# A change to a kernel

A Trainium2 kernel in raw Bass. Each change is traced through the code before it is run; then its result is given, and at the end why.

## The inputs

From the reference program:

~~~python
D_MODEL = 1024
BATCH = 1
SEQ = 256
DEPTH = 4
CTX_LEN = 256
GRID_W = 64
N_MIXERS = 3
EPS = 1e-6
NA_HEADS = 16
NA_HEAD_DIM = D_MODEL // NA_HEADS
NA_KH = 8
NA_KW = 16
NA_SCALE = NA_HEAD_DIM ** -0.5
RET_HEADS = 4
RET_QK_DIM = D_MODEL // RET_HEADS
RET_V_DIM = 2 * D_MODEL // RET_HEADS
RET_CHUNK = 128
ROPE_BASE = 10000.0
CONV_WIDTH = 31
FFN_HIDDEN = 2816
FFN_CONV_WIDTH = 3
N_NA_LAYERS = (DEPTH + 2) // 3
N_RET_LAYERS = (DEPTH + 1) // 3
N_CONV_LAYERS = DEPTH // 3
kernel_name = 'hybrid_na_retnet_conformer_dit'
F32 = jnp.float32
_drawn_inputs = setup_inputs
def setup_inputs(seed: int = 0) -> dict:
    key = jax.random.key(seed)
    ks = iter(jax.random.split(key, 48))
    D = D_MODEL
    def nrm(shape, scale):
        return jax.random.normal(next(ks), shape, F32) * scale
    base_logit = jnp.log(jnp.power(2.0, 5.0 + jnp.arange(RET_HEADS, dtype=F32)) - 1.0)
    return {
        'x': nrm((BATCH, SEQ, D), 1.0),
        'c': nrm((BATCH, D), 1.0),
        'ctx': nrm((BATCH, CTX_LEN, D), 1.0),
        'c_ctx': nrm((D,), 1.0),
        'ada_w': nrm((DEPTH, D, 6 * D), D ** -0.5),
        'ada_b': nrm((DEPTH, 6 * D), 0.02),
        'norm_mix': 1.0 + nrm((DEPTH, D), 0.1),
        'norm_ffn': 1.0 + nrm((DEPTH, D), 0.1),
        'na_w_qkv': nrm((N_NA_LAYERS, D, 3 * D), D ** -0.5),
        'na_w_o': nrm((N_NA_LAYERS, D, D), D ** -0.5),
        'na_q_gain': 1.0 + nrm((N_NA_LAYERS, NA_HEAD_DIM), 0.1),
        'na_k_gain': 1.0 + nrm((N_NA_LAYERS, NA_HEAD_DIM), 0.1),
        'na_rpb': nrm((N_NA_LAYERS, NA_HEADS, 2 * NA_KH - 1, 2 * NA_KW - 1), 0.1),
        'ret_w_q': nrm((N_RET_LAYERS, D, RET_HEADS * RET_QK_DIM), D ** -0.5),
        'ret_w_k': nrm((N_RET_LAYERS, D, RET_HEADS * RET_QK_DIM), D ** -0.5),
        'ret_w_v': nrm((N_RET_LAYERS, D, RET_HEADS * RET_V_DIM), D ** -0.5),
        'ret_w_g': nrm((N_RET_LAYERS, D, RET_HEADS * RET_V_DIM), D ** -0.5),
        'ret_w_o': nrm((N_RET_LAYERS, RET_HEADS * RET_V_DIM, D), (RET_HEADS * RET_V_DIM) ** -0.5),
        'ret_gn_gain': 1.0 + nrm((N_RET_LAYERS, RET_HEADS * RET_V_DIM), 0.1),
        'ret_decay_logit': base_logit + nrm((N_RET_LAYERS, 2, RET_HEADS), 0.1),
        'cv_w_pw1': nrm((N_CONV_LAYERS, D, 2 * D), D ** -0.5),
        'cv_b_pw1': nrm((N_CONV_LAYERS, 2 * D), 0.02),
        'cv_w_dw': nrm((N_CONV_LAYERS, CONV_WIDTH, D), CONV_WIDTH ** -0.5),
        'cv_b_dw': nrm((N_CONV_LAYERS, D), 0.02),
        'cv_ln_g': 1.0 + nrm((N_CONV_LAYERS, D), 0.1),
        'cv_ln_b': nrm((N_CONV_LAYERS, D), 0.02),
        'cv_w_pw2': nrm((N_CONV_LAYERS, D, D), D ** -0.5),
        'cv_b_pw2': nrm((N_CONV_LAYERS, D), 0.02),
        'ffn_w_up': nrm((DEPTH, D, 2 * FFN_HIDDEN), D ** -0.5),
        'ffn_w_dw': nrm((DEPTH, FFN_CONV_WIDTH, FFN_HIDDEN), FFN_CONV_WIDTH ** -0.5),
        'ffn_b_dw': nrm((DEPTH, FFN_HIDDEN), 0.02),
        'ffn_w_down': nrm((DEPTH, FFN_HIDDEN, D), FFN_HIDDEN ** -0.5),
    }
def setup_inputs(seed=0):
    import zlib
    import numpy as np
    out = dict(_drawn_inputs(seed))
    spreads = {}
    factors = {'na_q_gain': 4.091,
     'na_k_gain': 4.361,
     'na_rpb': 8.0,
     'cv_b_pw1': 8.0,
     'cv_b_dw': 8.0,
     'cv_ln_b': 8.0,
     'cv_b_pw2': 6.909,
     'ffn_b_dw': 3.375}
    for name, (base, spread) in spreads.items():
        noise = np.random.default_rng([zlib.crc32(name.encode()), seed]).standard_normal(out[name].shape)
        drawn = base * np.exp(spread * noise) if base else spread * noise
        out[name] = __import__('jax').numpy.asarray(drawn.astype(out[name].dtype))
    for name, factor in factors.items():
        out[name] = (out[name] * factor).astype(out[name].dtype)
    return out
~~~

## The kernel

This version passes the check below. Parts that the changes do not touch are left out, as marked.

~~~python
from contextlib import ExitStack
import numpy as np
import concourse.bass as bass
from concourse import mybir
F32 = mybir.dt.float32
F32R = mybir.dt.float32r
ALU = mybir.AluOpType
ACT = mybir.ActivationFunctionType
AX = mybir.AxisListType.X
P = 128
D = 1024
C = D // P
CTX = 256
SEQ = 256
T = CTX + SEQ
TB = T // P
DEPTH = 4
GRID_W = 64
EPS = 1e-6
ALL = slice(0, T)
CT = slice(0, CTX)
XT = slice(CTX, T)
NA_HEADS = 16
NA_HD = D // NA_HEADS
# ... lines 25 to 29 left out
RET_HEADS = 4
RET_QK = D // RET_HEADS
RET_V = 2 * D // RET_HEADS
# ... lines 33 to 39 stand in the diff
SLOTS = 4
LEAD = 3
GROUP = 8 * P
ADA_SLICES = 6 * D // 512
TILE_AT, ADA_AT = (0, 2, 5, 7), (1, 3, 4, 6)
FAR = 1e30
# ... lines 46 to 53 left out
def plan():
    group, tile, ready = 0, 0, 0
    layers = []
    for layer in range(DEPTH):
# ... lines 58 to 102 left out
def build(nc, x, ada_first, weights, ada_in, ada_bias, gain, na_gain, rpb, na_mask, rope, decay, dist, gn_gain,
# ... lines 104 to 106 left out
    with ctx:
        def sb(name, shape, dt=F32):
            return ctx.enter_context(nc.sbuf_tensor(name, shape, dt))
        def sem(name):
            return ctx.enter_context(nc.semaphore(name))
        X = sb("X", [P, C, T])
        Hhi = sb("Hhi", [P, C, T], F32R)
        Hlo = sb("Hlo", [P, C, T], F32R)
# ... lines 115 to 118 left out
        hb = sb("hb", [P, 2, T])
        total = sb("total", [P, T])
        square = sb("square", [P, 2, T])
        root = sb("root", [P, T])
        last_square = root
        rstd = sb("rstd", [P, T])
        rows = sb("rows", [4, 512])
        mod = sb("mod", [P, 2, 6 * C, 2])
        scale = sb("scale", [P, 2, C, 2])
        cfull = sb("cfull", [P, C, 2])
        csilu = sb("csilu", [P, C, 2])
        cparts = sb("cparts", [P, C, 4], F32R)
        bias_ada = sb("bias_ada", [P, DEPTH, 6 * C])
        gains = sb("gains", [P, DEPTH, 2, C])
        qk_gain = sb("qk_gain", [P, 2, 2])
        mask = sb("mask", [P, GRID_W])
        cos_sin = sb("cos_sin", [P, 2, SEQ])
        logit = sb("logit", [P, 2 * RET_HEADS])
        small = sb("small", [P, 3, 2 * RET_HEADS])
        log_gamma = sb("log_gamma", [P, 2 * RET_HEADS])
        gn = sb("gn", [P, RET_VC])
        cvb = sb("cvb", [P, 6, C])
        cvf = sb("cvf", [P, C, CONV_W])
        fff = sb("fff", [P, DEPTH, FC, 4])
        one = sb("one", [P, P])
        one_head = sb("one_head", [P, P])
        ident = sb("ident", [P, P])
        picker = sb("picker", [4, 2])
# ... lines 147 to 153 left out
        def region(*tensors):
            with ExitStack() as stack:
                return [stack.enter_context(nc.sbuf_tensor(n, s, dt)) for n, s, dt in tensors]
# ... lines 157 to 162 left out
        _, rel_in = region(("na_qk", [P, 2 * C * T], F32), ("rel_in", [P, NA_HEADS * 6, GRID_W], F32))
        _, na_sq, na_root = region(("na_skip", [P, 2 * C * T + 2 * TB * D + NA_HEADS * 6 * GRID_W], F32),
# ... lines 165 to 167 left out
            ("decay_t", [P, 2, DIST_W], F32))
        OT, Yhi, Ylo = region(("OT", [P, RET_VC, T], F32), ("Yhi", [P, RET_VC, T], F32R),
# ... lines 170 to 182 stand in the diff
        lo_split = sem("lo_split")
        weights_used = sem("weights_used")
        tile_free = sem("tile_free")
        c_loaded = sem("c_loaded")
        c_ready = sem("c_ready")
        lg_step = sem("lg_step")
        ada_rows_made = sem("ada_rows_made")
        rows_copied = sem("rows_copied")
        cols_made = sem("cols_made")
        mod_ready = sem("mod_ready")
        sum_step = sem("sum_step")
        last_squared = sem("last_squared")
        norm_summed = sem("norm_summed")
        norm_root = sem("norm_root")
        norm_rstd = sem("norm_rstd")
        norm_scaled = sem("norm_scaled")
        h_hi = sem("h_hi")
        h_ready = sem("h_ready")
        qk_squared = sem("qk_squared")
        qk_summed = sem("qk_summed")
# ... lines 203 to 231 left out
        gate_silu = sem("gate_silu")
        y_made = sem("y_made")
        y_hi = sem("y_hi")
# ... lines 235 to 257 left out
        taps, pool_taps = order[:CONV_W - POOL_TAPS], order[CONV_W - POOL_TAPS:]
# ... lines 259 to 261 left out
        def norm_tokens(layer, part):
            return XT if layer == DEPTH - 1 and part == 1 else ALL
        def residual_end(r):
            p = layers[r // 2]
# ... lines 266 to 278 stand in the diff
                sp.dma_start(raw[:, s, :], weights[s, :, :]).then_inc(raw_loaded[s], 16)
            with sp.Fori(1, n_groups // SLOTS) as lap:
                for s in range(SLOTS):
                    sp.wait_ge(weights_used, SLOTS * lap + (s - SLOTS + 1))
                    sp.dma_start(raw[:, s, :], weights[SLOTS * lap + s, :, :]).then_inc(raw_loaded[s], 16)
            last = layers[-1]
            sp.wait_ge(tile_free, FREE0 + last["down_tile"] + C)
            sp.dma_start(out, X[:, :, XT]).then_inc(out_stored, 16)
            sp.wait_ge(out_stored, 16)
        @block.gpsimd
        def _(pool):
# ... lines 290 to 294 left out
            def add_square(r, c, c_static, tok):
# ... lines 296 to 299 left out
                g.tensor_tensor(total[:, tok], total[:, tok], square[:, c_static % 2, tok], ALU.add)\
# ... lines 301 to 305 left out
                    add_square(r, c, c, tok)
            def pairs_staged(layer):
# ... lines 308 to 313 stand in the diff
                                      [[1, GRID_W], [RPB_H * RPB_W, NA_HEADS], [1, GRID_W]])
                        dst = rel_in[:, :, :].rearrange("p (h a) k -> p h a k", a=6)
                        g.dma_start(dst[64 * par:64 * par + 64, :, a, :], src).then_inc(rel_loaded, 16)
                pool.wait_ge(rel_loaded, 16 * 12 * (j + 1))
                pool.wait_ge(const_loaded, CONSTS_IN)
                g.tensor_tensor(rel[:, :, :, :].rearrange("p h a k -> p (h a) k"),
                                rel_in[:, :, ::-1],
                                mask[:, None, :].to_broadcast([P, NA_HEADS * 6, GRID_W]), ALU.add)\
# ... lines 322 to 326 left out
                for i in bodies(pool, C):
                    for par in range(2):
                        pool.wait_ge(scored, SCORED0 + u0 - n_units + n_units // 2 * (par + 1) + n_units * i)
                        half = slice(64 * par, 64 * par + 64)
                        g.tensor_copy(Qz[half, par, tok], QK[half, i, tok]).then_inc(q_staged, 1)
                pool.wait_ge(q_staged, 2 * C * (j + 1))
            g.memset(eps[:, :], EPS).then_inc(c_ready, 1)
# ... lines 334 to 337 left out
            for layer, p in enumerate(layers):
# ... lines 339 to 342 left out
                elif layer % 3 == 1:
                    def add(dst, a0, b0):
                        return g.tensor_tensor(dst, decay_t[:, 0, a0:a0 + CTX], decay_t[:, 1, b0:b0 + CTX], ALU.add)
                    for h in range(RET_HEADS):
# ... lines 347 to 352 left out
                        for b, (left, right) in enumerate((((P, 3 * P), (3 * P, P)), ((0, 2 * P), (2 * P, 0)),
# ... lines 354 to 356 left out
                            add(A[b][:, CT], *left).then_inc(mask_made, 1)
                            add(A[b][:, XT], *right).then_inc(mask_made, 1)
                    out_tile = p["mix_tile"] + 48
                else:
# ... lines 361 to 363 left out
                    for i in bodies(pool, 4):
                        for k in range(2):
                            c = 2 * i + k
                            pool.wait_ge(tap_done, TAP_STEPS * (c - 1) + TAP_FREE)
                            g.tensor_tensor(pooled[:, k, :], zeros[:, :], zeros[:, :], ALU.add).then_inc(tap_cleared, 1)
                            pool.wait_ge(tap_cleared, c + 2)
# ... lines 370 to 378 stand in the diff
                    out_tile = p["mix_tile"] + 16
                after_residual(r + 1, out_tile, norm_tokens(layer, 1))
                if layer < DEPTH - 1:
                    after_residual(r + 2, p["down_tile"], ALL)
        @block.tensor
        def _(pe):
            t = nc.tensor
            def three(dst, st, w, hi, lo, start, stop):
                t.matmul(dst, Whi[:, st.slot, w], hi, start=start, stop=False)
# ... lines 388 to 393 left out
            def tile(index, static, groups, hi, lo, tok, ready=None):
                pe.wait_ge(tile_free, index + 1)
                dst, k, count = bank[static % 4], 0, sum(n for _, n in groups)
                for st, n in groups:
                    pe.wait_ge(lo_split, st.n + 1)
                    for q in range(n):
                        if ready:
                            pe.wait_ge(ready[0], ready[1] + k + 1)
# ... lines 402 to 405 left out
            def two_tiles(index, steps, tok, ready, counts=(1, 1)):
                pe.wait_ge(tile_free, index + 2)
                pe.wait_ge(lo_split, steps[1].n + 1)
                for k in range(C):
                    pe.wait_ge(h_ready, ready + k + 1)
# ... lines 411 to 432 left out
            def ada_cols(index, n_rows=4):
                pe.wait_ge(rows_copied, index + 1)
                for q in range(4):
                    last = t.matmul(bank[7][:, 2 * q:2 * q + 2], rows[0:n_rows, P * q:P * q + P],
                                    picker[0:n_rows, :], start=True, stop=True)
                last.then_inc(cols_made, 1)
            def norm_sum(r, tok):
                pe.wait_ge(sum_step, (r + 1) * SUM_STEPS)
                t.matmul(bank[4][:, tok], one[:, :], total[:, tok], start=True, stop=False)
                pe.wait_ge(last_squared, r + 1)
                t.matmul(bank[4][:, tok], one[:, :], last_square[:, tok], start=False, stop=True)\
                    .then_inc(norm_summed, 1)
# ... lines 445 to 571 left out
            def retention(p):
# ... lines 573 to 580 left out
                def scores(h):
                    if h:
                        pe.wait_ge(weighted, 3 * h)
                    for kb in range(TB):
                        dst = bank[kb][:, :] if kb < 2 else bank[2][:, CTX * (kb - 2):CTX * (kb - 1)]
# ... lines 586 to 622 left out
            def conv(p):
                index = ADA_SLICES * 3 + 1
                for i, first in peeled(pe, 4):
                    for k in range(2):
                        ada_raw_slice(p["mix"] + 6 * k, 12, i, 6)
                        steps = [Step(p["mix"] + 6 * k + 4 + m, 12, i) for m in range(2)]
                        if first and k == 0:
                            two_tiles(p["mix_tile"], steps, ALL, p["mix_ready"])
                        else:
                            for m in range(2):
                                tile(p["mix_tile"] + 2 * k + m + 4 * i, 2 * k + m, [(steps[m], C)], Hhi, Hlo, ALL)
                        ada_cols(index + k + 2 * i, 2)
# ... lines 635 to 645 stand in the diff
                        .then_inc(ln_used, 1)
                for i, first in peeled(pe, 2):
                    if first:
                        two_tiles(p["mix_tile"] + 16, [Step(p["o"] + m) for m in range(2)], ALL, p["o_ready"])
                    for m in range(2 if first else 0, 4):
                        tile(p["mix_tile"] + 16 + m + 4 * i, m, [(Step(p["o"] + m, 4, i), C)], Hhi, Hlo, ALL)
            def ffn(layer, p):
                last_layer = layer == DEPTH - 1
                tok = XT if last_layer else ALL
# ... lines 655 to 680 left out
            pe.wait_ge(c_ready, 2)
            for s in range(4):
                if s >= 2:
                    pe.wait_ge(rows_copied, s - 1)
                for k in range(C):
                    if k % 2 == 0:
                        pe.wait_ge(ada_loaded[4 * s + k // 2], 16)
                    last = t.matmul(bank[5 + s % 2][0:2, :], csilu[:, k, :],
# ... lines 689 to 703 stand in the diff
                elif layer % 3 == 1:
                    retention(p)
# ... lines 706 to 709 left out
        def _(act):
            a = nc.scalar
            def split_group(st):
                act.wait_ge(raw_loaded[st.slot], 16 * (st.lap + 1))
                a.activation(Whi[:, st.slot, :], raw[:, st.slot, :], ACT.Copy).then_inc(hi_split, 1)
# ... lines 715 to 718 left out
            def square_last(r, tok):
                if r:
                    act.wait_ge(tile_free, FREE0 + residual_end(r))
# ... lines 722 to 734 stand in the diff
                k0 = C * r
# ... lines 736 to 742 stand in the diff
                        between[c]()
            def na(layer, p):
# ... lines 745 to 748 left out
                def root_of(k_static, k, tok):
                    act.wait_ge(qk_summed, qk0 + k + 1)
                    a.activation(na_root[:, k_static % 4, tok], bank[4 + k_static % 2][:, tok], ACT.Sqrt,
                                 bias=eps[:, :], scale=1.0 / NA_HD).then_inc(qk_root, 1)
# ... lines 753 to 774 left out
                def copy_turned(i, u):
# ... lines 776 to 779 left out
                    a.activation(probT[:, u % 2, keys], bank[4 + u % 2][:, keys], ACT.Copy).then_inc(p_copied, 1)
# ... lines 781 to 801 left out
                tok = XT if last_layer else ALL
                for c in range(C):
                    act.wait_ge(o_turned, C * j + c + 1)
                    a.activation(Hhi[:, c, tok], bank[c % 4][:, tok], ACT.Copy).then_inc(h_hi, 1)
                per = p["o_per"]
                for i in bodies(act, 2):
# ... lines 808 to 813 stand in the diff
                for i in bodies(act, 4):
                    for m in range(4):
                        split(Step(p["v"] + m, 4, i))
                act.wait_ge(lg_step, 6)
                def decays(h):
                    act.wait_ge(dist_loaded, 16 * (h + 1))
                    for way in range(2):
                        lg = log_gamma[:, RET_HEADS * way + h:RET_HEADS * way + h + 1]
                        a.activation(decay_t[:, way, :], decay_t[:, way, :], ACT.Exp, scale=lg).then_inc(decayed, 1)
                decays(0)
                for h in range(RET_HEADS):
# ... lines 825 to 828 left out
                    a.activation(sd4[:, :], mv[:, :, 1], ACT.Sqrt, bias=eps[:, :]).then_inc(gn_root, 1)
                for c in range(RET_VC):
                    act.wait_ge(gn_turned, c + 1)
                    a.activation(OT[:, c, :], bank[c % 4][:, :], ACT.Copy).then_inc(ot_copied, 1)
                a.preload_act_table(ACT.Silu)
                for i in bodies(act, 4):
# ... lines 835 to 844 stand in the diff
                        split(Step(p["o"] + m, 8, i))
            def conv(p):
                def chunk(i, k, last):
                        nxt = Step(p["mix"] + 6 * k + 6, 12, i)
                        act.wait_ge(weights_used, nxt.n)
                        a.activation(glu_s[:, k, :], bank[2 * k + 1][:, :], ACT.Sigmoid,
                                     bias=cvb[:, 1, bass.ds(2 * i + k, 1)]).then_inc(glu_sigmoid, 1)
                        act.sem_inc(hi_split, 8 if last else 4)
                        c = 2 * i + k
                        act.wait_ge(tile_free, FREE0 + p["mix_tile"] + 2 * k + 1 + 4 * i)
# ... lines 855 to 863 stand in the diff
                                split_group(nxt.ahead(4 if n == 4 else 5))
                a.preload_act_table(ACT.Sigmoid)
# ... lines 866 to 873 left out
                for c in range(C):
# ... lines 875 to 877 left out
                    a.activation(square[:, c % 2, :], Wc[:, c, :], ACT.Square).then_inc(ln_square, 1)
                act.wait_ge(ln_used, C)
                a.activation(root[:, :], bank[5][:, :], ACT.Sqrt, bias=eps[:, :], scale=1.0 / D).then_inc(ln_mean, 1)
                a.preload_act_table(ACT.Silu)
                for c in range(C):
                    act.wait_ge(ln_scaled, c + 1)
                    a.activation(hb[:, c % 2, :], hb[:, c % 2, :], ACT.Silu, bias=cvb[:, 4, c:c + 1],
                                 scale=cvb[:, 3, c:c + 1]).then_inc(ln_silu, 1)
                    act.wait_ge(ln_silu, c + 1)
                    a.activation(Hhi[:, c, :], hb[:, c % 2, :], ACT.Copy).then_inc(h_hi, 1)
# ... lines 888 to 891 left out
            def ffn(layer, p):
# ... lines 893 to 896 left out
                for i in bodies(act, FC // 2):
                    for m in range(4):
# ... lines 899 to 907 left out
                        else:
                            a.activation(Ghi[:, k + 2 * i, tok], cv[:, k, tok], ACT.Copy).then_inc(g_hi, 1)
# ... lines 910 to 912 left out
                for i in bodies(act, 2, last_layer):
                    for m in range(per):
# ... lines 915 to 931 stand in the diff
                if layer % 3 == 2:
                    first = p["first_ada"]
                    split_group(Step(first + 3))
                    norm_apply(layer, 0, first, {
                        0: lambda: act.sem_inc(hi_split, 4),
                        3: lambda: split_group(Step(first + 8)), 5: lambda: split_group(Step(first + 9))})
                else:
                    norm_apply(layer, 0)
# ... lines 940 to 954 left out
        def _(dve):
# ... lines 956 to 967 left out
            def ada_store(index, layer, s):
                dve.wait_ge(cols_made, index + 1)
                v.tensor_tensor(mod[:, layer % 2, bass.ts(s, 4), :],
# ... lines 971 to 976 stand in the diff
                if layer == 0:
                    dve.wait_ge(mod_ready, 12 if part else 4)
                else:
                    dve.wait_ge(mod_ready, ADA_SLICES * (layer + 1))
# ... lines 981 to 1002 stand in the diff
                        low(c - 1)
                    if c in between:
                        between[c]()
                low(C - 1)
            def residual(layer, part, src, m, tok, bias=None):
                for half, hs in halves(tok):
                    gate = mod[:, layer % 2, bass.ds(C * (3 * part + 2) + m, 1), half]
                    last = v.scalar_tensor_tensor(X[:, m, hs], src[:, hs], gate, X[:, m, hs], ALU.mult, ALU.add)
                last.then_inc(tile_free, 1)
            def projected(layer, first, stride, per, tok, unroll=False):
                part = 1 if stride == 3 else 0
# ... lines 1014 to 1030 left out
            def na(layer, p):
# ... lines 1032 to 1035 left out
                for part, tok in ((0, XT if last_layer else ALL), (1, ALL)):
                    def normed(m, k, tok):
                        dve.wait_ge(qk_root, qk0 + k + 1)
                        v.reciprocal(na_root[:, m, tok], na_root[:, m, tok]).then_inc(qk_rstd, 1)
                        dve.wait_ge(qk_rstd, qk0 + k + 1)
                        v.scalar_tensor_tensor(QK[:, k, tok], bank[m][:, tok], qk_gain[:, j, part:part + 1],
                                               na_root[:, m, tok], ALU.mult, ALU.mult).then_inc(tile_free, 1)
# ... lines 1043 to 1065 left out
                def peaks(i, u):
# ... lines 1067 to 1069 left out
                    if b >= 2:
                        a0 = 2 if b == 2 else 0
                        sx = bank[u % 4][:, XT].rearrange("p (r k) -> p r k", k=GRID_W)
                        v.tensor_tensor(sx, sx, rel[:, 2 * i + par, a0:a0 + 4, :], ALU.add).then_inc(biased, 1)
# ... lines 1074 to 1076 left out
                def store(i, u):
                    par, b = units[u]
                    dve.wait_ge(attended, u0 + 2 + u + 1 + n_units * i)
                    v.reciprocal(rinv[:, u % 4:u % 4 + 1], psum_p[:, u % 4:u % 4 + 1]).then_inc(inverted, 1)
                    dve.wait_ge(inverted, u0 + u + 1 + n_units * i)
                    v.tensor_scalar(O[:, b, bass.ts(2 * i + par, NA_HD)], bank[6 + u % 2][:, 0:NA_HD],
                                    rinv[:, u % 4:u % 4 + 1], None, ALU.mult).then_inc(o_stored, 1)
# ... lines 1084 to 1096 left out
                for c in range(C):
                    dve.wait_ge(h_hi, p["o_ready"] + c + 1)
                    v.tensor_tensor(Hlo[:, c, tok], bank[c % 4][:, tok], Hhi[:, c, tok].bitcast(F32), ALU.subtract)\
                        .then_inc(h_ready, 1)
                if layer:
                    projected(layer, p["o"], 1, 4, tok)
                else:
                    for i in bodies(dve, 2):
                        for m in range(4):
# ... lines 1106 to 1111 left out
                            residual(layer, 0, bank[m], m + 4 * i, ALL)
                            split(st.ahead(2))
                            if m % 2:
                                s = 8 + m // 2 + 2 * i
# ... lines 1116 to 1121 stand in the diff
                        st = Step(p["mix"] + 2 * k + 1, 4, i)
                        dve.wait_ge(weights_used, st.n + 1)
                        first, second = bank[2 * k], bank[2 * k + 1]
                        j = 2 * k + 4 * i
                        dve.wait_ge(rope_step, 2 * k + 1 + 4 * i)
                        v.tensor_tensor(rope_t[:, 0, :], first[:, XT], cos, ALU.mult)
                        v.tensor_tensor(rope_t[:, 1, :], first[:, XT], sin, ALU.mult)
                        v.tensor_copy(QKr[:, j, CT], first[:, CT]).then_inc(tile_free, 1)
                        v.tensor_tensor(rope_t[:, 2, :], second[:, XT], sin, ALU.mult)
# ... lines 1131 to 1139 left out
                def weighted_scores(h):
                    dve.wait_ge(ret_scored, h + 1)
                    for b in range(3):
                        dve.wait_ge(mask_made, 6 * h + 2 * b + 2)
                        v.scalar_tensor_tensor(A[b], bank[b][:, :], RET_QK ** -0.5, A[b],
                                               ALU.mult, ALU.mult).then_inc(weighted, 1)
                weighted_scores(0)
                for h in range(RET_HEADS):
# ... lines 1148 to 1156 left out
                    v.reciprocal(sd4[:, :], sd4[:, :]).then_inc(gn_rstd, 1)
                    dve.wait_ge(gn_rstd, h + 1)
                    for b in range(TB):
                        v.tensor_scalar(On[:, b, RET_V * h:RET_V * (h + 1)], bank[4 + b][:, :], mv[:, b, 0:1],
                                        sd4[:, b:b + 1], ALU.subtract, ALU.mult).then_inc(gn_done, 1)
# ... lines 1162 to 1173 stand in the diff
                u3 = U[:, :, :].rearrange("p k (s n) -> p k s n", s=2)
                w4 = Wc[:, :, :].rearrange("p c (s n) -> p c s n", s=2)
                z4 = odd[:, :, :].rearrange("p k (s n) -> p k s n", s=2)
                index = ADA_SLICES * 3 + 1
                def chunk(i, k, last):
# ... lines 1179 to 1181 left out
                        v.scalar_tensor_tensor(U[:, k, :], bank[2 * k][:, :], cvb[:, 0, bass.ds(c, 1)], glu_s[:, k, :],
                                               ALU.add, ALU.mult).then_inc(tile_free, 1)
# ... lines 1184 to 1188 left out
                        for n, tap in enumerate(taps):
                            w = cvf[:, bass.ds(c, 1), tap]
                            shift = tap - mid
                            lo, hi = max(0, -shift), min(CTX, CTX - shift)
                            acc = w4[:, c, :, :] if n % 2 == 0 else z4[:, k, :, :]
                            src = u3[:, k, :, lo + shift:hi + shift]
# ... lines 1195 to 1197 left out
                            elif n == 1:
                                v.memset(z4[:, k, :, 0:lo], 0.0)
                                v.tensor_scalar(acc[:, :, lo:hi], src, w, None, ALU.mult).then_inc(tap_done, 1)
# ... lines 1201 to 1209 left out
                        v.tensor_tensor(Wc[:, c, :], Wc[:, c, :], odd[:, k, :], ALU.add).then_inc(tap_done, 1)
                        dve.wait_ge(tap_pooled, 4 + POOL_TAPS * (c + 1))
                        dve.wait_ge(tap_done, done + len(taps) + 1)
                        v.tensor_tensor(Wc[:, c, :], Wc[:, c, :], pooled[:, k, :], ALU.add).then_inc(tap_done, 1)
# ... lines 1214 to 1222 left out
                v.tensor_scalar(rstd[:, :], bank[4][:, :], 1.0 / D, None, ALU.mult).then_inc(ln_mean, 1)
                dve.wait_ge(ln_mean, 1)
                for c in range(C):
                    v.tensor_tensor(Wc[:, c, :], Wc[:, c, :], rstd[:, :], ALU.subtract).then_inc(ln_centred, 1)
# ... lines 1227 to 1237 left out
                for c in range(C):
                    if c >= 2:
                        dve.wait_ge(h_ready, p["o_ready"] + c - 1)
                    v.tensor_tensor(hb[:, c % 2, :], Wc[:, c, :], rstd[:, :], ALU.mult).then_inc(ln_scaled, 1)
# ... lines 1242 to 1255 left out
            def ffn(layer, p):
# ... lines 1257 to 1260 left out
                for i in bodies(dve, FC // 2):
                    for m in range(4):
# ... lines 1263 to 1271 left out
                        if m % 2 == 0:
# ... lines 1273 to 1276 left out
                            v.tensor_scalar(c3, u3, f[:, 0, 1:2], f[:, 0, 3:4], ALU.mult, ALU.add).then_inc(ffn_tap, 1)
                            dve.wait_ge(ffn_tap, 2 * FC * layer + 2 * k + 1 + 4 * i)
                            v.scalar_tensor_tensor(c3[:, :, 1:], u3[:, :, :-1], f[:, 0, 0:1], c3[:, :, 1:],
                                                   ALU.mult, ALU.add).then_inc(ffn_tap, 1)
                            dve.wait_ge(ffn_tap, 2 * FC * layer + 2 * k + 2 + 4 * i)
                            v.scalar_tensor_tensor(c3[:, :, :-1], u3[:, :, 1:], f[:, 0, 2:3], c3[:, :, :-1],
                                                   ALU.mult, ALU.add).then_inc(tile_free, 1)
                            split(st)
                        else:
                            dve.wait_ge(gelu_done, FC * layer + k + 1 + 2 * i)
                            v.tensor_tensor(cv[:, k, tok], cv[:, k, tok], bank[m][:, tok], ALU.mult)\
# ... lines 1288 to 1290 left out
                            v.tensor_tensor(Glo[:, j, tok], cv[:, k, tok], Ghi[:, j, tok].bitcast(F32), ALU.subtract)\
                                .then_inc(g_ready, 1)
                    if per == 8:
                        ada_store(ADA_SLICES * (layer + 1) + 1 + i, layer + 1, 1 + i)
                projected(layer, p["down"], 3, 12, tok, last_layer)
# ... lines 1296 to 1318 stand in the diff
                if layer % 3 == 2:
                    first = p["first_ada"]
                    split_group(Step(first + 3))
                    norm_apply(layer, 0, {
# ... lines 1323 to 1359 left out
    for layer in range(DEPTH):
# ... lines 1361 to 1393 left out
def _constants():
# ... lines 1395 to 1397 left out
    na_mask = np.tile(np.where(inside, 0.0, -FAR), (2, 1)).astype(np.float32)
# ... lines 1399 to 1408 left out
    return {
# ... lines 1410 to 1413 left out
        "pick": np.tile(np.eye(2, dtype=np.float32), (2, 1)),
    }
def kernel(**inputs):
# ... lines 1417 to 1420 left out
    arrays = {
# ... lines 1422 to 1427 left out
        "na_gain": np.tile(np.stack([a["na_q_gain"], a["na_k_gain"]], axis=1), (1, 1, 2)).transpose(2, 0, 1),
# ... lines 1429 to 1447 left out
~~~

## The check

Each version is built for the chip and then run in the instruction-level simulator with its race detector on. The run must end, and the outputs must be finite and agree with the reference within bounds. A version can fail by a data race, a semaphore race, a deadlock, NaN or inf, wrong values, a read of memory that it has not written, or a refusal by the build. The simulator fills memory that was never written with NaN and refuses most reads of bytes that still belong to an earlier tile.

## Change 1, to the kernel above

~~~diff
--- before.py
+++ after.py
@@ -33,7 +33,7 @@
 RET_VC = 2 * D // P
 DIST_W = 5 * P
 CONV_W = 31
-POOL_TAPS = 14
+POOL_TAPS = 12
 FFN_H = 2816
 FC = FFN_H // P
 DOWN = (8, 8, 6)
@@ -170,13 +170,14 @@
                               ("Ylo", [P, RET_VC, T], F32R))
         _, rope_t = region(("ret_skip", [P, 2 * C * T + 2 * TB * 2 * D], F32), ("rope_t", [P, 4, SEQ], F32))
         A = [hb[:, 0, :], square[:, 0, :], square[:, 1, :]]
-        gated = [hb[:, 0, :], hb[:, 1, :], square[:, 0, :], square[:, 1, :]]
+        ring = [hb[:, 0, :], hb[:, 1, :], square[:, 0, :], square[:, 1, :]]
         U, odd, pooled, prods, Wc, glu_s, zeros = region(
             ("U", [P, 2, T], F32), ("odd", [P, 2, T], F32), ("pooled", [P, 2, T], F32), ("prods", [P, 4, T], F32),
             ("Wc", [P, C, T], F32), ("glu_s", [P, 2, T], F32), ("zeros", [P, T], F32))
         bank = [ctx.enter_context(nc.psum_tensor(f"bank{b}", [P, 512], F32)) for b in range(8)]
         ada_loaded = [sem(f"ada_loaded{s}") for s in range(16)]
         raw_loaded = [sem(f"raw_loaded{s}") for s in range(SLOTS)]
+        first_loaded = sem("first_loaded")
         const_loaded = sem("const_loaded")
         x_loaded = sem("x_loaded")
         hi_split = sem("hi_split")
@@ -266,13 +267,17 @@
             return p["up_tile"] if r % 2 else p["mix_tile"]
         def halves(tok):
             return ((1, XT),) if tok == XT else ((0, CT), (1, XT))
-        CONSTS = [(ada_bias, bias_ada), (gain, gains), (na_gain, qk_gain), (na_mask, mask),
+        FIRST_CONSTS = [(ada_bias, bias_ada), (pick, picker), (ones, one)]
+        CONSTS = [(gain, gains), (na_gain, qk_gain), (na_mask, mask),
                   (rope, cos_sin), (decay, logit), (gn_gain, gn), (cv_bias, cvb), (cv_filter, cvf),
-                  (ffn_filter, fff), (ones, one), (head_ones, one_head), (identity, ident), (pick, picker)]
+                  (ffn_filter, fff), (head_ones, one_head), (identity, ident)]
         CONSTS_IN = 16 * len(CONSTS)
         block = ctx.enter_context(nc.Block())
         @block.sync
         def _(sp):
+            for src, dst in FIRST_CONSTS:
+                full = dst[tuple(slice(None) for _ in dst.shape)]
+                sp.dma_start(full, src).then_inc(first_loaded, 16)
             for q in range(16):
                 sp.dma_start(ada_raw[:, q, :], ada_first[q, :, :]).then_inc(ada_loaded[q], 16)
             for s in range(SLOTS):
@@ -308,6 +313,7 @@
                 j = layer // 3
                 r = 2 * layer
                 pool.wait_ge(norm_summed, r + 1)
+                pool.wait_ge(ada_rows_made, 4)
                 for par in range(2):
                     for a in range(6):
                         src = bass.AP(rpb.tensor, j * NA_HEADS * RPB_H * RPB_W + (a + 5 - par) * RPB_W - 48,
@@ -370,9 +376,9 @@
                             for n, tap in enumerate(pool_taps):
                                 shift = tap - mid
                                 lo, hi = max(0, -shift), min(CTX, CTX - shift)
-                                ring = (POOL_TAPS * k + n) % 4
+                                place = (POOL_TAPS * k + n) % 4
                                 acc = pooled[:, k, :].rearrange("p (s n) -> p s n", s=2)[:, :, lo:hi]
-                                made = prods[:, ring, :].rearrange("p (s n) -> p s n", s=2)[:, :, lo:hi]
+                                made = prods[:, place, :].rearrange("p (s n) -> p s n", s=2)[:, :, lo:hi]
                                 pool.wait_ge(tap_made, POOL_TAPS * c + n + 1)
                                 pool.wait_ge(tap_pooled, 4 + POOL_TAPS * c + n)
                                 g.tensor_tensor(acc, acc, made, ALU.add).then_inc(tap_pooled, 1)
@@ -635,11 +641,11 @@
                 ada_raw_slice(p["last_ada"], 0, 0, 6)
                 ada_raw_slice(p["last_ada"] + 4, 0, 0, 5)
                 ada_cols(index + C, 2)
-                ada_cols(index + C + 1, 2)
                 for c in range(C):
                     pe.wait_ge(tap_done, TAP_FREE + TAP_STEPS * (c + 1))
                     last = t.matmul(bank[4][:, :], one[:, :], Wc[:, c, :], start=c == 0, stop=c == C - 1)
                 last.then_inc(ln_stat, 1)
+                ada_cols(index + C + 1, 2)
                 for c in range(C):
                     pe.wait_ge(ln_square, c + 1)
                     t.matmul(bank[5][:, :], one[:, :], square[:, c % 2, :], start=c == 0, stop=c == C - 1)\
@@ -689,15 +695,19 @@
                                     ada_raw[:, 4 * s + k // 2, 512 * (k % 2):512 * (k % 2) + 512],
                                     start=k == 0, stop=k == C - 1)
                 last.then_inc(ada_rows_made, 1)
-                if s:
+                if s == 0:
+                    pe.wait_ge(first_loaded, 16 * len(FIRST_CONSTS))
+                else:
                     ada_cols(s - 1, 2)
+                if s == 2:
+                    norm_sum(0, ALL)
             ada_cols(3, 2)
             pe.wait_ge(const_loaded, CONSTS_IN)
             pe.wait_ge(c_ready, 4)
             for layer, p in enumerate(layers):
                 if layer % 3 == 2:
                     gap_slice(p["first_ada"], 2 * layer, ALL, ADA_SLICES * (layer + 1))
-                else:
+                elif layer:
                     norm_sum(2 * layer, ALL)
                 if layer % 3 == 0:
                     na(layer, p)
@@ -722,13 +732,16 @@
                 else:
                     act.wait_ge(x_loaded, 16)
                 a.activation(last_square[:, tok], X[:, C - 1, tok], ACT.Square).then_inc(last_squared, 1)
-            def norm_apply(layer, part, gap=None, between={}):
-                tok = norm_tokens(layer, part)
-                r = 2 * layer + part
+            def root_of_norm(r, tok):
                 square_last(r, tok)
                 act.wait_ge(norm_summed, r + 1)
                 a.activation(root[:, tok], bank[4][:, tok], ACT.Sqrt, bias=eps[:, :], scale=1.0 / D)\
                     .then_inc(norm_root, 1)
+            def norm_apply(layer, part, gap=None, between={}):
+                tok = norm_tokens(layer, part)
+                r = 2 * layer + part
+                if r:
+                    root_of_norm(r, tok)
                 if gap is not None:
                     act.wait_ge(weights_used, gap + 4)
                     a.activation(rows[:, :], bank[6][0:4, :], ACT.Copy).then_inc(rows_copied, 1)
@@ -736,7 +749,7 @@
                 for c in range(C):
                     act.wait_ge(norm_scaled, k0 + c + 1)
                     for half, hs in halves(tok):
-                        last = a.activation(Hhi[:, c, hs], hb[:, c % 2, hs], ACT.Identity,
+                        last = a.activation(Hhi[:, c, hs], ring[c % 4][:, hs], ACT.Identity,
                                             bias=mod[:, layer % 2, 3 * C * part + c, half:half + 1])
                     last.then_inc(h_hi, 1)
                     if c in between:
@@ -808,6 +821,10 @@
                     for m in range(per):
                         split(Step(p["o"] + m, per, i))
             def retention(p):
+                act.wait_ge(lg_step, 2)
+                a.activation(small[:, 1, :], small[:, 0, :], ACT.Exp, scale=-1.0).then_inc(lg_step, 1)
+                act.wait_ge(lg_step, 3)
+                a.activation(small[:, 2, :], small[:, 1, :], ACT.Ln, bias=1.0).then_inc(lg_step, 1)
                 for i in bodies(act, 4):
                     for m in range(4):
                         split(Step(p["mix"] + m, 4, i))
@@ -835,10 +852,10 @@
                     for m in range(4):
                         st = Step(p["g"] + m, 4, i)
                         act.wait_ge(weights_used, st.n + 1)
-                        a.activation(gated[m], bank[m][:, :], ACT.Silu).then_inc(gate_silu, 1)
+                        a.activation(ring[m], bank[m][:, :], ACT.Silu).then_inc(gate_silu, 1)
                         split(st)
                         act.wait_ge(y_made, m + 1 + 4 * i)
-                        a.activation(Yhi[:, m + 4 * i, :], gated[m], ACT.Copy).then_inc(y_hi, 1)
+                        a.activation(Yhi[:, m + 4 * i, :], ring[m], ACT.Copy).then_inc(y_hi, 1)
                 a.preload_act_table(ACT.Sqrt)
                 for i in bodies(act, 2):
                     for m in range(8):
@@ -855,9 +872,9 @@
                         for n, tap in enumerate(pool_taps):
                             shift = tap - mid
                             lo, hi = max(0, -shift), min(CTX, CTX - shift)
-                            ring = (POOL_TAPS * k + n) % 4
+                            place = (POOL_TAPS * k + n) % 4
                             act.wait_ge(tap_pooled, POOL_TAPS * c + n + 1)
-                            a.activation(prods[:, ring, :].rearrange("p (s n) -> p s n", s=2)[:, :, lo:hi],
+                            a.activation(prods[:, place, :].rearrange("p (s n) -> p s n", s=2)[:, :, lo:hi],
                                          U[:, k, :].rearrange("p (s n) -> p s n", s=2)[:, :, lo + shift:hi + shift],
                                          ACT.Identity, scale=cvf[:, bass.ds(c, 1), tap]).then_inc(tap_made, 1)
                             if not last and n in (4, 7):
@@ -915,17 +932,14 @@
                         split(Step(p["down"] + m, per, i))
             act.dma_start(cfull[:, :, :], ada_in).then_inc(c_loaded, 16)
             act.dma_start(X[:, :, :], x).then_inc(x_loaded, 16)
-            for src, dst in CONSTS:
-                full = dst[tuple(slice(None) for _ in dst.shape)]
-                act.dma_start(full, src).then_inc(const_loaded, 16)
             act.wait_ge(c_loaded, 16)
             a.activation(csilu[:, :, :], cfull[:, :, :], ACT.Silu).then_inc(c_ready, 1)
             act.wait_ge(c_ready, 2)
             a.activation(cparts[:, :, 0:2], csilu[:, :, :], ACT.Copy).then_inc(c_ready, 1)
-            act.wait_ge(lg_step, 2)
-            a.activation(small[:, 1, :], small[:, 0, :], ACT.Exp, scale=-1.0).then_inc(lg_step, 1)
-            act.wait_ge(lg_step, 3)
-            a.activation(small[:, 2, :], small[:, 1, :], ACT.Ln, bias=1.0).then_inc(lg_step, 1)
+            for src, dst in CONSTS:
+                full = dst[tuple(slice(None) for _ in dst.shape)]
+                act.dma_start(full, src).then_inc(const_loaded, 16)
+            root_of_norm(0, ALL)
             for n in range(LEAD):
                 split(Step(n - LEAD))
             for layer, p in enumerate(layers):
@@ -971,6 +985,9 @@
                                 bank[7][:, 0:8].rearrange("p (q s) -> p q s", s=2),
                                 bias_ada[:, layer, bass.ts(s, 4)].unsqueeze(2).to_broadcast([P, 4, 2]), ALU.add)\
                     .then_inc(mod_ready, 1)
+            def invert_root(r, tok):
+                dve.wait_ge(norm_root, r + 1)
+                v.reciprocal(rstd[:, tok], root[:, tok]).then_inc(norm_rstd, 1)
             def norm_apply(layer, part, between={}):
                 tok = norm_tokens(layer, part)
                 r = 2 * layer + part
@@ -981,22 +998,22 @@
                 v.scalar_tensor_tensor(scale[:, part, :, :], mod[:, layer % 2, C * (3 * part + 1):C * (3 * part + 2), :],
                                        1.0, gains[:, layer, part, :].unsqueeze(2).to_broadcast([P, C, 2]),
                                        ALU.add, ALU.mult)
-                dve.wait_ge(norm_root, r + 1)
-                v.reciprocal(rstd[:, tok], root[:, tok]).then_inc(norm_rstd, 1)
+                if r:
+                    invert_root(r, tok)
                 dve.wait_ge(norm_rstd, r + 1)
                 ready = layers[layer]["ffn_ready" if part else "mix_ready"]
                 def low(c):
                     dve.wait_ge(h_hi, ready + c + 1)
                     for half, hs in halves(tok):
-                        last = v.scalar_tensor_tensor(Hlo[:, c, hs], hb[:, c % 2, hs],
+                        last = v.scalar_tensor_tensor(Hlo[:, c, hs], ring[c % 4][:, hs],
                                                       mod[:, layer % 2, 3 * C * part + c, half:half + 1],
                                                       Hhi[:, c, hs].bitcast(F32), ALU.add, ALU.subtract)
                     last.then_inc(h_ready, 1)
                 for c in range(C):
-                    if c >= 2:
-                        dve.wait_ge(h_ready, ready + c - 1)
+                    if c >= 4:
+                        dve.wait_ge(h_ready, ready + c - 3)
                     for half, hs in halves(tok):
-                        last = v.scalar_tensor_tensor(hb[:, c % 2, hs], X[:, c, hs], scale[:, part, c, half:half + 1],
+                        last = v.scalar_tensor_tensor(ring[c % 4][:, hs], X[:, c, hs], scale[:, part, c, half:half + 1],
                                                       rstd[:, hs], ALU.mult, ALU.mult)
                     last.then_inc(norm_scaled, 1)
                     if c:
@@ -1116,6 +1133,14 @@
                                 ada_store(s, 0, s)
             def retention(p):
                 cos, sin = cos_sin[:, 0, :], cos_sin[:, 1, :]
+                v.tensor_scalar(small[:, 1, :], logit[:, :], -1.0, None, ALU.mult).then_inc(lg_step, 1)
+                dve.wait_ge(lg_step, 1)
+                v.tensor_tensor(small[:, 0, :], small[:, 1, :], logit[:, :], ALU.max).then_inc(lg_step, 1)
+                dve.wait_ge(lg_step, 4)
+                v.scalar_tensor_tensor(log_gamma[:, :], logit[:, :], 0.0, small[:, 2, :], ALU.min, ALU.subtract)\
+                    .then_inc(lg_step, 1)
+                dve.wait_ge(lg_step, 5)
+                v.tensor_scalar(log_gamma[:, :], log_gamma[:, :], -1e-25, None, ALU.min).then_inc(lg_step, 1)
                 for i in bodies(dve, 4):
                     for k in range(2):
                         split(Step(p["mix"] + 2 * k, 4, i))
@@ -1162,12 +1187,12 @@
                 for i in bodies(dve, 4):
                     for m in range(4):
                         dve.wait_ge(gate_silu, m + 1 + 4 * i)
-                        v.scalar_tensor_tensor(gated[m], OT[:, m + 4 * i, :], gn[:, bass.ds(m + 4 * i, 1)],
-                                               gated[m], ALU.mult, ALU.mult).then_inc(y_made, 1)
+                        v.scalar_tensor_tensor(ring[m], OT[:, m + 4 * i, :], gn[:, bass.ds(m + 4 * i, 1)],
+                                               ring[m], ALU.mult, ALU.mult).then_inc(y_made, 1)
                         dve.wait_ge(y_made, m + 1 + 4 * i)
                         split(Step(p["g"] + m, 4, i))
                         dve.wait_ge(y_hi, m + 1 + 4 * i)
-                        v.tensor_tensor(Ylo[:, m + 4 * i, :], gated[m], Yhi[:, m + 4 * i, :].bitcast(F32),
+                        v.tensor_tensor(Ylo[:, m + 4 * i, :], ring[m], Yhi[:, m + 4 * i, :].bitcast(F32),
                                         ALU.subtract).then_inc(tile_free, 1)
                 projected(1, p["o"], 2, 8, ALL)
             def conv(p):
@@ -1296,23 +1321,18 @@
             dve.sem_inc(tile_free, FREE0)
             for s, n in ((g_ready, 2), (rope_step, 1), (scored, SCORED0), (tap_done, TAP_FREE), (tap_pooled, 4), (exped, 4), (p_copied, 2), (o_stored, 4), (p_turned, 2), (attended, 2)):
                 dve.sem_inc(s, n)
-            dve.wait_ge(const_loaded, CONSTS_IN)
+            dve.wait_ge(c_ready, 3)
+            v.tensor_tensor(cparts[:, :, 2:4], csilu[:, :, :], cparts[:, :, 0:2].bitcast(F32), ALU.subtract)\
+                .then_inc(c_ready, 1)
+            dve.wait_ge(first_loaded, 16 * len(FIRST_CONSTS))
             for s in range(4):
                 dve.wait_ge(ada_rows_made, s + 1)
                 v.tensor_copy(rows[0:2, :], bank[5 + s % 2][0:2, :]).then_inc(rows_copied, 1)
                 ada_store(s, 0, s)
-            dve.wait_ge(c_ready, 3)
-            v.tensor_tensor(cparts[:, :, 2:4], csilu[:, :, :], cparts[:, :, 0:2].bitcast(F32), ALU.subtract)\
-                .then_inc(c_ready, 1)
-            v.tensor_scalar(small[:, 1, :], logit[:, :], -1.0, None, ALU.mult).then_inc(lg_step, 1)
-            dve.wait_ge(lg_step, 1)
-            v.tensor_tensor(small[:, 0, :], small[:, 1, :], logit[:, :], ALU.max).then_inc(lg_step, 1)
+                if s == 2:
+                    invert_root(0, ALL)
+            dve.wait_ge(const_loaded, CONSTS_IN)
             v.tensor_scalar(qk_gain[:, :, 0:1], qk_gain[:, :, 0:1], NA_HD ** -0.5, None, ALU.mult)
-            dve.wait_ge(lg_step, 4)
-            v.scalar_tensor_tensor(log_gamma[:, :], logit[:, :], 0.0, small[:, 2, :], ALU.min, ALU.subtract)\
-                .then_inc(lg_step, 1)
-            dve.wait_ge(lg_step, 5)
-            v.tensor_scalar(log_gamma[:, :], log_gamma[:, :], -1e-25, None, ALU.min).then_inc(lg_step, 1)
             for n in range(LEAD):
                 split(Step(n - LEAD))
             for layer, p in enumerate(layers):
~~~

### Trace

1. The hunks, in order.
 - `POOL_TAPS` 14 to 12.
 - `gated` is renamed `ring`, and semaphore `first_loaded` is new.
 - The constants are split into `FIRST_CONSTS` (3, on sync) and `CONSTS` (11).
 - `pairs_staged` gains `wait_ge(ada_rows_made, 4)`.
 - The local `ring` becomes `place` in Pool and ACT.
 - `ada_cols(index + C + 1, 2)` moves behind the `ln_stat` matmuls.
 - At startup PE waits on `first_loaded` and runs `norm_sum(0, ALL)` at s == 2, in bank 4.
 - ACT gets `root_of_norm`, called early for r = 0. Norms use the four-place `ring` (`hb`, `square`).
 - The log-gamma chain moves into `retention` on ACT and DVE.
 - DVE gets `invert_root`, called inside the startup loop for r = 0 and inside `norm_apply` only `if r`. The `cparts` subtraction moves earlier.

2. Tap places. With 12 taps, `12 * k + n` mod 4 equals n mod 4, and the global index 12c + n gives the same. ACT's write N waits for `tap_pooled` N + 1. Pool's step N - 4 raises it to 4 + (N - 4) + 1 = N + 1, so N = 4 waits for 5, the release of product 0. The last, c = 7, n = 11, is N = 95 and waits for 96. `n in (4, 7)` still lies below 12. `TAP_STEPS` and `TAP_FREE` are defined in lines left out, so their dependence on 12 cannot be read.

3. Constants. Three loads of 16 give `first_loaded` 48, and PE and DVE both wait for the full total. PE needs `picker` and `one`; DVE needs `bias_ada`. The other eleven give 176, matching `CONSTS_IN`. DVE waits for it before `qk_gain` and `gains`, PE before the layers, Pool before `mask`. ACT has no such wait, but its first `norm_scaled` wait follows DVE's. Every constant is covered.

4. Does the early `norm_sum(0)` deadlock? PE s = 0 writes bank 5. At s = 1 it writes bank 6 and runs `ada_cols(0)`. At s = 2 it waits for `rows_copied` 1, writes bank 5, runs `ada_cols(1)` after `rows_copied` 2, then `norm_sum(0)`. That needs Pool's sums and ACT's `last_squared` 1. ACT reaches its square after `c_ready` 2, issued DMAs and `x_loaded`, with no need of PE. DVE at s = 2 copies rows and waits for `cols_made` 3, which PE gives at s = 3, then waits for `norm_root` 1. PE's s = 3 rows need only `rows_copied` 2. `ada_cols(3)` needs `rows_copied` 4, which DVE gives after inverting. No printed cycle exists. Bank 4 is apart from banks 5, 6 and 7.

5. Does an early `norm_summed` let Pool overwrite `ada_raw`? The new wait for `ada_rows_made` 4 comes before the `rel_in` DMAs, and the fourth increment sits on the last matmul of s = 3. The DMAs cannot start before the last such read. ACT's early splits write `Whi`, whose placement is in a left-out line.

6. The four-place ring. At c = 4 DVE waits for `h_ready` at `ready + 1`, which is `low(0)`. At c = 7 it waits for `ready + 4`, which is `low(3)`. `low` itself waits for `h_hi`, so ACT's read is finished too. For c = 2 and 3 the ring is `square`. Pool's squares of norm 0 end before `sum_step`, then `norm_summed`, `norm_root` and `norm_rstd`, so that reuse is ordered. Later squares follow residuals, which follow the tiles that consumed all `h_ready`.

7. The log-gamma chain. DVE raises `lg_step` to 1, waits, raises it to 2. ACT waits for 2 and 3 and raises it to 3 and 4. DVE waits for 4, then 5, and reaches 6, which ACT awaits before `decays`. All producers of one value are chained. It is notable that DVE waits for its own increments at 1 and 5.

8. The moved `ada_cols`. It writes bank 7, while the LN sum is in bank 4. Whether DVE or ACT needs that `cols_made` before the last tap lies in left-out lines; the printed chunk tail shows no such wait.

9. The removed reciprocal in `norm_apply`. Before the change DVE issued `v.scalar_tensor_tensor(scale[:, part, :, :], ...)`, without an increment, then `v.reciprocal(...).then_inc(norm_rstd, 1)`, then `dve.wait_ge(norm_rstd, r + 1)`. The increment came from an instruction behind the scale write, so the wait also covered `scale`. For r = 1 and above `invert_root` still stands between them, and the cover remains.

10. The same lines at r = 0. The reciprocal ran in the startup loop after `ada_store(2, 0, 2)`, leaving `norm_rstd` at 1. Then came s = 3, the const wait, `qk_gain` and the splits. In `norm_apply(0, 0)` DVE waits for `mod_ready` 4, writes `scale[:, 0, :, :]`, skips `if r: invert_root(r, tok)`, and meets `wait_ge(norm_rstd, 1)`, already true. The next instruction, c = 0, writes `ring[0]` and reads `scale[:, 0, 0, half:half + 1]` as its per-partition scalar.

11. Does anything else order that pair? The scale write carries no `then_inc`, and at r = 0 no DVE instruction with an increment stands between it and the read, so no semaphore reports it. `mod_ready` was awaited before it. For c = 0 the `h_ready` wait is skipped (`c >= 4`), and `low` does not run. Queue order remains. The Trainium skill, in "VectorE: DVE Perf Modes", says the DRAIN does not make a same-engine read-after-write safe. A [P,1] value read as the next operation's scalar came back stale when no semaphore stood between. Step 7's self-waits are the same protection, absent here.

12. Weighing. Counts, constants, ring reuse and the startup order hold on the printed lines. The unseen `TAP_STEPS` and LN lines leave small doubts and come later in the run. The unordered write and read of `scale` occur on every schedule, at the first normalisation of layer 0, ahead of every other doubt. The race detector should report a data race on DVE between the `scale` write and the first scaled product.

Verdict before the run: it fails with a data race (chance of passing: 7 in 100).

### Result

The version failed with a data race.

~~~text
RaceCondition: Single-core race (core 0)
READ(scale) without proper synchronization with prior op WRITE(scale) which is DVE instruction #15, but this READ is only synchronized with DVE instructions through #10.
Prior Instruction I-9948 : DVE TensorScalarPtr wait:S[mod_ready]>=4 out=[dt.float32@scale_set:[[32, 128], [1, 16]]] in=[dt.float32@mod_set+16:[[192, 128], [1, 16]], 1, dt.float32@gains_set:[[64, 128], [1, 8], [0, 2]]] op0=AluOpType.add reverse0=False op1=AluOpType.mult reverse1=False apply_transpose=False is_tensor_scalar_addr=False is_scalar_tensor_tensor=True is_tensor_tensor_scan=False negate_second_output=False 
Current Instruction I-9950 : DVE TensorScalarPtr wait:S[norm_rstd]>=1 out=[dt.float32@hb_set:[[1024, 128], [1, 256]]] in=[dt.float32@X_set:[[4096, 128], [1, 256]], dt.float32@scale_set:[[32, 128], [1, 1]], dt.float32@rstd_set:[[512, 128], [1, 256]]] op0=AluOpType.mult reverse0=False op1=AluOpType.mult reverse1=False apply_transpose=False is_tensor_scalar_addr=False is_scalar_tensor_tensor=True is_tensor_tensor_scan=False negate_second_output=False 
~~~

## Trying a fix

Steps 10 and 11 found this fault. I-9948, DVE #15, is the `scale` write after `mod_ready` 4. I-9950 is the first scaled product, which waits only for `norm_rstd` 1, raised back in the startup loop. Order reaches #10 alone. The repair must count the `scale` write itself.

~~~diff
--- before.py
+++ after.py
@@ -197,4 +197,5 @@
         norm_root = sem("norm_root")
         norm_rstd = sem("norm_rstd")
+        scale_made = sem("scale_made")
         norm_scaled = sem("norm_scaled")
         h_hi = sem("h_hi")
@@ -998,8 +999,9 @@
                 v.scalar_tensor_tensor(scale[:, part, :, :], mod[:, layer % 2, C * (3 * part + 1):C * (3 * part + 2), :],
                                        1.0, gains[:, layer, part, :].unsqueeze(2).to_broadcast([P, C, 2]),
-                                       ALU.add, ALU.mult)
+                                       ALU.add, ALU.mult).then_inc(scale_made, 1)
                 if r:
                     invert_root(r, tok)
                 dve.wait_ge(norm_rstd, r + 1)
+                dve.wait_ge(scale_made, r + 1)
                 ready = layers[layer]["ffn_ready" if part else "mix_ready"]
                 def low(c):
~~~

Each norm writes `scale` once, so `scale_made` stands at r + 1 after that write, and DVE's wait for r + 1 covers it at r = 0 as well. DVE alone raises and awaits the count, so no cycle arises. The early reciprocal stays. The uncounted `qk_gain` write lies before this wait and is covered too. The remaining risk is a hidden fault in the left-out tap counts, in the LN lines around the moved `ada_cols`, or in reuse of `square`. Chance of passing: 77 in 100.

The patched version passed the check.

The pass confirms that counting the `scale` write closes the race; the patched version was not run on a chip. The patch cures the fault and gives up no part of the change: the early reciprocal and `norm_sum(0, ALL)` stay. At r = 0 the added wait orders only DVE's own work. For later norms `norm_rstd` already gave that order, so there it adds a count and no new order. The pass also shows no fault in the tap counts, the moved `ada_cols` or the reuse of `square`. The try's "must" is too strong: a count on a DVE instruction behind the `scale` write covers that write too, as the reciprocal did before the change.

## Why change 1 failed

The rule that decides the case is that a DVE read of what an earlier DVE instruction wrote needs a wait or an explicit drain between them. The check enforces it, and the Trainium skill's page on VectorE perf modes says that the DRAIN does not make a same-engine read-after-write safe. Before the change the reciprocal behind the `scale` write carried the increment that the wait counted. A chip is exposed too, since the two are consecutive DVE operations: the skill reports a `[P,1]` result of `tensor_reduce` read stale as the next operation's scalar in every trial without a semaphore. This exact pair was not run on a chip.

The trace in hindsight. Steps 9 to 11 decided it: the lost cover of `norm_rstd`, its value already 1, and the adjacent read of `scale`. Recounted, 48 and 176 for the constants, tap index 95 with wait 96, ring waits `ready + 1` and `ready + 4`, and `lg_step` 1 to 6 all hold.

Steps 2, 5 and 8 left open `TAP_STEPS`, the placement of `Whi` and the moved `ada_cols`. The patched version keeps all three and passes, so the check finds no fault in them. Step 12 put the `scale` pair ahead of every other doubt, which is false for step 5: ACT's startup splits into `Whi` wait for `norm_summed` 1, not for `ada_rows_made` 4, and can run before the `scale` write.

To carry over. When an instruction that carries an increment is moved earlier or made conditional, list the unsignalled writes on the same engine that its wait also covered, and check the first trip, where the wait may already be met.
